# A change to a kernel

A Trainium2 kernel in Tile. Each change is traced through the code before it is run; then its result is given, and at the end why.

## The inputs

From the reference program:

~~~python
D_MODEL = 1024
BATCH = 1
SEQ = 1024
DEPTH = 1
DEC_BATCH = 8
DEC_SEQ = 1
PAST_LEN = 4096
PAGE_SIZE = 128
GDN_HEADS = 8
GDN_DK = 128
GDN_DV = 128
GDN_CONV = 4
GDN_CHUNK = 64
GDN_QK = GDN_HEADS * GDN_DK
GDN_V = GDN_HEADS * GDN_DV
GDN_CONV_CH = 2 * GDN_QK + GDN_V
SWA_Q_HEADS = 16
SWA_KV_HEADS = 4
SWA_GROUP = SWA_Q_HEADS // SWA_KV_HEADS
SWA_HD = 64
SWA_Q = SWA_Q_HEADS * SWA_HD
SWA_KV = SWA_KV_HEADS * SWA_HD
WINDOW = 128
D_FF = 2816
FFN_CONV = 3
IN_WIDTHS = (GDN_CONV_CH, GDN_V, GDN_HEADS, GDN_HEADS, SWA_Q, SWA_KV, SWA_KV, D_MODEL, D_MODEL)
IN_WIDTH = GDN_CONV_CH + GDN_V + 2 * GDN_HEADS + SWA_Q + 2 * SWA_KV + 2 * D_MODEL
EPS = 1e-6
kernel_name = "hybrid_gdn_swa_convffn_adaln_step"
_drawn_inputs = setup_inputs
def setup_inputs(seed: int = 0) -> dict:
    key = jax.random.key(seed)
    ks = jax.random.split(key, 32)
    f32 = jnp.float32
    D = D_MODEL
    def nrm(k, shape, s=1.0):
        return jax.random.normal(k, shape, f32) * s
    dt = jnp.exp(jax.random.uniform(ks[12], (DEPTH, GDN_HEADS), f32, math.log(1e-3), math.log(1e-1)))
    return {
        'x_prompt': nrm(ks[0], (BATCH, SEQ, D)),
        'x_sample': nrm(ks[1], (DEC_BATCH, DEC_SEQ, D)),
        'c_prompt': nrm(ks[2], (BATCH, D)),
        'c_sample': nrm(ks[3], (DEC_BATCH, D)),
        'state_gdn_S': nrm(ks[4], (DEPTH, DEC_BATCH, GDN_HEADS, GDN_DK, GDN_DV), 0.1),
        'state_gdn_conv': nrm(ks[5], (DEPTH, DEC_BATCH, GDN_CONV - 1, GDN_CONV_CH)),
        'cache_swa_k': nrm(ks[6], (DEPTH, DEC_BATCH, WINDOW, SWA_KV_HEADS, SWA_HD)),
        'cache_swa_v': nrm(ks[7], (DEPTH, DEC_BATCH, WINDOW, SWA_KV_HEADS, SWA_HD)),
        'state_ffn_conv': nrm(ks[8], (DEPTH, DEC_BATCH, FFN_CONV - 1, D_FF)),
        'w_mod': nrm(ks[9], (DEPTH, D, 6 * D), 0.5 * D ** -0.5),
        'b_mod': nrm(ks[10], (DEPTH, 6 * D), 0.02),
        'norm1_w': 1.0 + nrm(ks[11], (DEPTH, D), 0.05),
        'norm2_w': 1.0 + nrm(ks[13], (DEPTH, D), 0.05),
        'w_in': nrm(ks[14], (DEPTH, D, IN_WIDTH), D ** -0.5),
        'gdn_conv_w': nrm(ks[15], (DEPTH, GDN_CONV, GDN_CONV_CH), GDN_CONV ** -0.5),
        'gdn_a_log': jnp.log(jax.random.uniform(ks[16], (DEPTH, GDN_HEADS), f32, 1.0, 16.0)),
        'gdn_dt_bias': dt + jnp.log(-jnp.expm1(-dt)),
        'gdn_onorm_w': 1.0 + nrm(ks[17], (DEPTH, GDN_DV), 0.05),
        'w_gdn_out': nrm(ks[18], (DEPTH, GDN_V, D), GDN_V ** -0.5),
        'swa_sinks': nrm(ks[19], (DEPTH, SWA_Q_HEADS)),
        'w_swa_out': nrm(ks[20], (DEPTH, SWA_Q, D), SWA_Q ** -0.5),
        'w_o': nrm(ks[21], (DEPTH, D, D), D ** -0.5),
        'w_ffn_gate': nrm(ks[22], (DEPTH, D, D_FF), D ** -0.5),
        'w_ffn_up': nrm(ks[23], (DEPTH, D, D_FF), D ** -0.5),
        'ffn_conv_w': nrm(ks[24], (DEPTH, FFN_CONV, D_FF), FFN_CONV ** -0.5),
        'ffn_conv_b': nrm(ks[25], (DEPTH, D_FF), 0.02),
        'w_ffn_down': nrm(ks[26], (DEPTH, D_FF, D), D_FF ** -0.5),
        'final_norm_w': 1.0 + nrm(ks[27], (D,), 0.05),
    }
def setup_inputs(seed=0):
    import zlib
    import numpy as np
    out = dict(_drawn_inputs(seed))
    spreads = {}
    factors = {'gdn_onorm_w': 8.0, 'swa_sinks': 8.0, 'ffn_conv_b': 8.0}
    for name, (base, spread) in spreads.items():
        noise = np.random.default_rng([zlib.crc32(name.encode()), seed]).standard_normal(out[name].shape)
        drawn = base * np.exp(spread * noise) if base else spread * noise
        out[name] = __import__('jax').numpy.asarray(drawn.astype(out[name].dtype))
    for name, factor in factors.items():
        out[name] = (out[name] * factor).astype(out[name].dtype)
    return out
~~~

## The kernel

This version passes the check below. Parts that the changes do not touch are left out, as marked.

~~~python
from contextlib import ExitStack, nullcontext
from itertools import chain, islice
import concourse.bass as bass
import concourse.tile as tile
from concourse import mybir
from concourse.masks import make_identity
from concourse._compat import with_exitstack
F32 = mybir.dt.float32
F32R = mybir.dt.float32r
U32 = mybir.dt.uint32
AF = mybir.ActivationFunctionType
ALU = mybir.AluOpType
# ... lines 13 to 15 left out
P = 128
NP = 1024
NS = 8
NT = NP + NS
KC = 8
H = 8
NCH = 8
FT = 22
# ... lines 24 to 27 left out
QUARTERS = [(0, 256), (256, 256), (512, 260), (772, 260)]
HALF = [(0, 512), (512, 520)]
QW = 260
KEPT = {"ident", "ones", "mhalf", "phalf", "vecs", "fcw", "mT", "a2"}
COL_GATE, COL_BETA, COL_SQ = 3072, 4096, 4112
COL_SK, COL_SV, COL_GA, COL_GB = 5136, 5392, 5648, 6672
# ... lines 34 to 49 left out
class Step:
    def __init__(self, ctx, tc, I, O):
        self.ctx, self.tc, self.nc, self.I, self.O = ctx, tc, tc.nc, I, O
        self.cp = self.pool("cp", 1)
        self.dr = self.pool("dr", 1, DRAM)
        self.wctx, self.bctx = ExitStack(), ExitStack()
        self.b1 = self.pool("b1", 1, ctx=self.bctx, side="right")
        self.cp2 = self.pool("cp2", 1, ctx=self.wctx)
        self.where = self.pool("wp", 1, ctx=self.wctx), 2, 1
        self.pmm = self.pool("pmm", 2, PSUM)
        self.pmf = self.pool("pmf", 1, PSUM)
        self.mm, self.turn = [self.pmm], 0
        self.n, self.bufs = 0, {}
        self.lo_engine = None
        self.filler, self.ahead, self.fill_psum = iter(()), False, self.pmf
        self.steps, self.at, self.every = [], 0, 1
    def pool(self, name, bufs, space=None, ctx=None, side=None):
        kw = {} if space is None else {"space": space}
        if side:
            kw["side"] = side
        if space != DRAM:
            kw["reuse_waits"] = "tile"
        return (ctx or self.ctx).enter_context(self.tc.tile_pool(name=name, bufs=bufs, **kw))
    def t(self, pool, shape, tag, dt=F32, bufs=None):
        self.n += 1
        bufs = self.bufs.setdefault((id(pool), tag), bufs)
        kw = {} if bufs is None else {"bufs": bufs}
        return pool.tile(shape, dt, tag=tag, name=f"{tag}_{self.n}", **kw)
# ... lines 78 to 104 left out
    def split(self, hi, lo, x, eng=None):
        self.nc.scalar.activation(hi, x, AF.Copy)
        (eng or self.nc.vector).tensor_tensor(lo, x, hi.bitcast(F32), op=ALU.subtract)
    def load_split(self, pool, shape, src, tags, bufs, raws, home=None):
        raw = self.t(pool, shape, "raw", bufs=raws)
        self.w_load = self.nc.sync.dma_start(raw, src)
        hi, lo = (self.t(home or pool, shape, tag, F32R, bufs=None if home else bufs) for tag in tags)
        self.split(hi, lo, raw, self.lo_engine)
        return hi, lo
    def load_w(self, src, width=P, where=None, tags=("wh", "wl"), home=None):
        pool, bufs, raws = where or self.where
# ... lines 116 to 119 left out
        for _ in self.project_steps(*args, **kw):
# ... lines 121 to 140 left out
    def next_mm(self):
        self.turn = (self.turn + 1) % len(self.mm)
        return self.mm[self.turn]
    def mm3(self, ps, whi, wlo, xhi, xlo, first, last, **kw):
        mm = self.nc.tensor.matmul
        mm(ps, whi, xhi, start=first, stop=False, **kw)
        mm(ps, whi, xlo, start=False, stop=False, **kw)
        self.last_mm = mm(ps, wlo, xhi, start=False, stop=last, **kw).ins
# ... lines 149 to 151 left out
    def transpose(self, out, in_):
        p = in_.shape[0]
        self.nc.tensor.transpose(out, in_, self.ident[:p, :p])
    def vectors(self, pool, psum):
        nc, I = self.nc, self.I
        rows = self.t(pool, [P, 2, P], "pc")
# ... lines 158 to 166 left out
        ps = self.t(psum, [P, 512], "pt")
# ... lines 168 to 180 left out
        nc, I = self.nc, self.I
# ... lines 182 to 188 left out
        ps = self.t(psum, [P, KC, 9], "pt")
# ... lines 190 to 201 left out
        for lo in range(16, 48, 4):
# ... lines 203 to 205 left out
    def modulation(self, pool, psum, ptag, lo, tags, rtag):
        nc = self.nc
        ps = self.t(psum, [P, 512], ptag)
        w = self.I["w_mod"][0][:, lo * P:(lo + 4) * P].rearrange("(k p) c -> p k c", p=P)
        for k0 in range(0, KC, 4):
            ws = []
# ... lines 212 to 218 left out
        rows = self.t(pool, [P, 512], rtag)
        nc.vector.tensor_copy(rows, ps)
        ps = self.t(psum, [P, 4, 9], ptag)
# ... lines 222 to 241 left out
        lo, n = PARTS[t]
# ... lines 243 to 249 left out
    def modulate_part(self, pool, psum, t, xs, a, sh):
        nc = self.nc
        hi, lo = self.h[t]
# ... lines 253 to 273 left out
    def decays(self, pool, psum):
        nc, I = self.nc, self.I
        pool_, bufs, raws = self.where
# ... lines 277 to 281 left out
        for t, (lo, n) in enumerate(PARTS):
# ... lines 283 to 293 left out
        raw = self.t(pool, [P, 9, 16], "ko", bufs=1)
# ... lines 295 to 330 left out
        ps = self.t(self.pmf, [P, 512], "mm")
# ... lines 332 to 345 left out
        rows = self.t(pool, [64, 256], "ko", bufs=1)
# ... lines 347 to 358 left out
        nc, I = self.nc, self.I
# ... lines 360 to 370 left out
        self.first = self.first_head(pool)
# ... lines 372 to 378 left out
        mm, self.mm = self.mm, [self.pmm, self.pmm, self.pmf]
# ... lines 380 to 382 left out
        self.mm = mm
# ... lines 384 to 409 left out
        for _ in self.first:
# ... lines 411 to 415 left out
            self.conv_tile(pool, tile_, out, "raw")
# ... lines 417 to 436 left out
    def key_pair(self, pool, i, kx):
        nc = self.nc
        KH = [self.t(pool, [P, NP], "kh", F32R, bufs=2) for _ in range(2)]
        KL = [self.t(pool, [P, NP], "kl", F32R, bufs=2) for _ in range(2)]
        def k_out(t, ps):
            lo, n = PARTS[t]
            np_ = min(n, NP - lo)
            for s in range(2):
                a, b = slice(s * 64, s * 64 + 64), slice(64 - s * 64, 128 - s * 64)
                src = ps[a, :np_]
                hi = KH[s][a, lo:lo + np_]
# ... lines 448 to 458 left out
    def query_pair(self, pool, qt):
        nc = self.nc
        Qp = [self.t(pool, [P, NP], "qst", F32R, bufs=8) for _ in range(2)]
        def q_out(t, ps):
            lo, n = PARTS[t]
            np_ = min(n, NP - lo)
            for r in range(2):
                a, b = slice(r * 64, r * 64 + 64), slice(64 - r * 64, 128 - r * 64)
                hi = Qp[r][a, lo:lo + np_]
# ... lines 468 to 508 left out
        lo = max(0, n - 1) * P
# ... lines 510 to 555 left out
    def sample_cache(self, pool, psum, kx, vx):
        nc, I = self.nc, self.I
# ... lines 558 to 581 left out
        for hq in range(16):
            p, r, g = hq // 8, hq % 8, hq // 4
            src = self.qs[(hq % 2) * 64:(hq % 2) * 64 + 64, hq // 2, :]
            nc.vector.tensor_copy(qa[(g % 2) * 64:(g % 2) * 64 + 64, p, :, r], src)
        self.samples = kv, qa
    def sample_softmax(self, pool, psum):
        nc, I = self.nc, self.I
# ... lines 589 to 601 left out
        ps = self.t(self.pmf, [P, P], "mm")
# ... lines 603 to 605 left out
        for p in range(2):
            src = I["swa_sinks"][0][p * 8:p * 8 + 8].rearrange("(r o) -> r o", o=1)
# ... lines 608 to 614 left out
        nc.scalar.activation(pr, ps, AF.Exp, bias=sk[:, 3:4], accum_out=sk[:, 4:5])
# ... lines 616 to 618 left out
        ps = self.t(self.pmf, [P, P], "mm")
# ... lines 620 to 691 left out
        for _ in range(n):
# ... lines 693 to 695 left out
    def turn_rows(self, pool):
        nc, I = self.nc, self.I
        self.xT = self.t(self.dr, [KC, P, NT], "xT")
        def load(c):
            x = self.t(pool, [P, NP], "raw")
            w = min(P, NT - c)
            src = I["x_prompt"][0][c:c + P, :] if w == P else I["x_sample"].rearrange("b s d -> (b s) d")
            nc.sync.dma_start(x[:w], src)
            return x
        chunks = range(0, NT, P)
# ... lines 706 to 731 left out
    def delta_prepare(self, pool, psum, h):
        nc = self.nc
        K, Q, V = self.kqv[h]
        G = self.t(pool, [P, NCH, P], "G", bufs=1)
        rows = self.drow[h * NCH:(h + 1) * NCH]
# ... lines 737 to 743 left out
        for a, src in ((0, K), (1, Q)):
# ... lines 745 to 762 left out
        A = self.t(pool, [P, NCH, P], "A", bufs=2)
# ... lines 764 to 786 left out
    def delta_scan(self, pool, psum, h, prep):
        nc, sg = self.nc, self.sg
        (K, Qd, _), W = self.kqv[h], self.W
        _, kd, A, vn, n2, c1 = prep
        S = None
        self.steps, self.at, self.every = [], 0, 2
        def step(ins):
            if h + 2 >= H:
                self.steps.append(ins.ins)
# ... lines 796 to 924 left out
    def conv_states(self, pool, psum):
        nc, I = self.nc, self.I
# ... lines 927 to 929 left out
        for c0 in range(0, 24, 8):
            rows = self.t(pool, [24, NP], "vch")
# ... lines 932 to 953 left out
    def sample_delta(self):
        nc, I = self.nc, self.I
# ... lines 956 to 977 left out
        ps = self.t(self.psm, [P, 1], "mm")
# ... lines 979 to 997 left out
        rows = small(H, P, r=1)[:2 * NS]
        for h0 in (0, 4):
# ... lines 1000 to 1003 left out
            nc.scalar.copy(rows[:, h0:h0 + 4, :], ps)
            yield
        pks = self.t(self.psm, [P, H, NS, 2], "mm")
        for h in range(H):
            self.transpose(pks[:, h].rearrange("p b a -> p (b a)"), rows[:, h, :])
        yield
        pk, dl, o = small(H, NS, 2), small(H, NS), small(H, NS)
        nc.vector.tensor_tensor(pk, pks, bc(eg, 3, 2), op=ALU.mult)
        nc.vector.tensor_scalar_mul(dl, v, 0.5)
        nc.vector.tensor_tensor(dl, dl, pk[:, :, :, 0], op=ALU.subtract)
        nc.vector.tensor_tensor(dl, dl, beta, op=ALU.mult)
        yield
        ps = self.t(self.psm, [H * NS, P], "mm")
# ... lines 1017 to 1019 left out
        dlr = self.t(self.dr, [H, NS, P], "dlr")
# ... lines 1021 to 1023 left out
        nc.vector.tensor_tensor(o, o, pk[:, :, :, 1], op=ALU.add)
        nc.vector.tensor_tensor(pr, o, o, op=ALU.mult)
        yield
        ps = self.t(self.psm, [H * NS, 1], "mm")
# ... lines 1028 to 1033 left out
        nc.sync.dma_start(self.oa[:, :, NP:NT].rearrange("i p b -> p i b"), o)
        for h in range(H):
            if h % 4 == 0:
                yield
            db = self.t(self.b1, [P, KC, 384], "b1l0", F32R).bitcast(F32).rearrange("p k n -> p (k n)") if h == 0 else db
# ... lines 1039 to 1053 left out
    def rows_spread(self, dg, n):
        out = self.t(self.psm, [P, n], "mm")
        self.nc.tensor.matmul(out, self.ones[:n, :], dg[:n, :n], start=True, stop=True)
        return out
    def load_part(self, pool, src, t):
        lo, n = PARTS[t]
        hi = self.t(pool, [P, KC, n], f"b2h{t}", F32R, bufs=1)
        lw = self.t(pool, [P, KC, n], f"b2l{t}", F32R, bufs=1)
        raw = lw.bitcast(F32)
        for k in range(0, KC, 2):
            self.nc.sync.dma_start(raw[:, k:k + 2], src[k:k + 2, :, lo:lo + n].rearrange("k p n -> p k n"))
            self.split(hi[:, k:k + 2], lw[:, k:k + 2], raw[:, k:k + 2])
        return hi, lw
    def sigmoid(self, out, ps, th):
        self.nc.scalar.activation(th, ps, AF.Tanh, scale=0.5)
        self.nc.vector.tensor_scalar(out, th, 0.5, 0.5, op0=ALU.mult, op1=ALU.add)
    def weave(self, *streams):
        tc = self.tc
        p = end = tc.cur_priority
        for gen, start, step in streams:
            at = tc.cur_priority = p + start
            for _ in gen:
                if start < 10000:
                    end = max(end, tc.cur_priority)
                at += step
                tc.cur_priority = max(at, tc.cur_priority) if step == 1 else at
# ... lines 1080 to 1082 left out
    def later(self, f, by=1000000):
# ... lines 1084 to 1088 left out
    def gates(self):
        nc = self.nc
        self.sgb, self.sga = self.t(self.dr, [8, P, NT], "sgb"), self.t(self.dr, [8, P, NT], "sga")
        tiles = [(col + j * P, dst[j]) for col, dst in ((COL_GB, self.sgb), (COL_GA, self.sga)) for j in range(8)]
        load = lambda i: self.win(tiles[i][0], where=self.fill_where[i % len(self.fill_where)])
        ahead = None
        for i, (col, dst) in enumerate(tiles):
            w, ahead = ahead or load(i), None
            def out(t, ps):
                lo, n = PARTS[t]
                s = self.t(self.gt[0], [P, 384], self.gt[1], bufs={"gt": 2, "sgx": 3}.get(self.gt[1]))[:, :n]
                nc.scalar.activation(s, ps, AF.Tanh, scale=0.5)
                nc.gpsimd.tensor_scalar(s, s, 0.5, 0.5, op0=ALU.mult, op1=ALU.add)
                nc.sync.dma_start(dst[:, lo:lo + n], s)
            for t in range(3):
                for step in self.project_steps(w, self.h, out, (t,), self.fill_psum):
                    if self.ahead and ahead is None and i < 15:
                        ahead = load(i + 1)
                    yield
    def branches(self, pool, pool2):
        nc, I = self.nc, self.I
        ob = [self.load_part(pool2, self.ob, t) for t in range(3)]
        ub = [self.t(pool, [P, KC, n], f"t{t}", bufs=1) for t, (_, n) in enumerate(PARTS)]
        self.fill_where, self.gt, self.ahead, self.fill_psum = [self.where], (pool, "sgx"), True, None
        for _ in self.filler:
            pass
        samples = self.sample_delta()
        gate = lambda src, j, t: self.gate_part(pool, src[j][:, PARTS[t][0]:PARTS[t][0] + PARTS[t][1]], t)
        def yb_out(t, ps):
            nc.vector.tensor_tensor(ub[t][:, j, :], ps, gate(self.sgb, j, t), op=ALU.mult)
        def ya_out(t, ps):
# ... lines 1120 to 1123 left out
            for q, (lo, m) in enumerate(QUARTERS):
                c, e = max(lo, r0), min(lo + m, r0 + n)
                if c < e:
                    self.split(*(x[:, j, c - lo:e - lo] for x in self.mix[q]), u[:, c - r0:e - r0])
        for j in range(6):
            w = self.load_w(I["w_swa_out"][0][:, j * P:(j + 1) * P])
            for t in range(3):
                if j or t == 2:
                    with self.tc.issue_after(self.last_mm):
                        next(samples, None)
                self.project(w, ob, yb_out, (t,))
        w = [self.load_w(I["w_swa_out"][0][:, j * P:(j + 1) * P]) for j in (6, 7)]
        for _ in samples:
            pass
        oa = {}
        for t in range(3):
            for j in (6, 7):
                self.project(w[j - 6], ob, yb_out, (t,))
            oa[t] = self.load_part(pool2, self.oa, t)
        self.bctx.close()
        self.bm = self.pool("bm", 1, side="right")
        self.mix = [tuple(self.t(self.bm, [P, KC, QW], f"bm{x}{q}", F32R)[:, :, :n] for x in "hl")
                    for q, (_, n) in enumerate(QUARTERS)]
# ... lines 1147 to 1155 left out
    def gate_part(self, pool, src, t):
        s = self.t(pool, [P, 384], "sgx", bufs=3)[:, :PARTS[t][1]]
        self.nc.sync.dma_start(s, src)
        return s
    def pair_tiles(self, p):
        tags = ("bmh2", "bml2", "pk2", "pk3", "pk4", "pk5", "bmh3") if p else \
            ("bmh0", "bml0", "bmh1", "bml1", "pk6", "pk0", "pk1")
        return [self.room(tag, [P, KC, QW]) for tag in tags]
    def room(self, tag, shape):
        pool = self.bm if tag[0] == "b" else self.pk if int(tag[2]) < 4 else self.pk2
        return self.t(pool, shape, tag, F32R)
    def output_pass(self, pool, q):
        nc = self.nc
        lo, n = QUARTERS[q]
        x1 = self.x1[q // 2][:, :, lo - HALF[q // 2][0]:][:, :, :n]
        def add(t, ps):
            self.add_gated(t, ps, j, 16)
            sq = self.t(pool, [P, QW], "nsq" if j else "nss", bufs=2)[:, :n]
            if q == 3 and j > 4:
                nc.vector.tensor_tensor(sq, x1[:, j, :], x1[:, j, :], op=ALU.mult)
            else:
                nc.scalar.activation(sq, x1[:, j, :], AF.Square)
            if j == 0:
                self.squares[q] = [sq]
            elif j < 6:
                s = self.squares[q][0]
                nc.vector.tensor_tensor(s, s, sq, op=ALU.add)
            else:
                self.squares[q].append(sq)
        for j in range(8):
            if q == 0:
                self.wo.append(self.output_weights(j))
            nc.sync.dma_start(x1[:, j, :], self.xT[j][:, lo:lo + n])
            if q or j:
                self.project(self.wo[j], self.mix, add, parts=(q,), cols=QUARTERS)
            else:
                ps = self.t(self.next_mm(), [P, 512], "mm")[:, :n]
                (wh, wl), (xh, xl) = self.wo[0], self.mix[0]
                for i in range(3 * KC):
                    w, x, k = (wh, (xh, xl)[i % 2], i // 2) if i < 2 * KC else (wl, xh, i - 2 * KC)
                    nc.tensor.matmul(ps, w[:, k, :], x[:, k, :], start=i == 0, stop=i == 3 * KC - 1)
                add(0, ps)
            nc.sync.dma_start(self.x1d[j][:, lo:lo + n], x1[:, j, :])
            yield
    def output_weights(self, j):
        src = self.I["w_o"][0][:, j * P:(j + 1) * P]
        raw = self.t(self.pw, [P, NP], "raw", bufs=3)
        self.nc.sync.dma_start(raw.rearrange("p (k c) -> p k c", k=KC), src.rearrange("(k p) c -> p k c", p=P))
        if j in (0, 2):
            w = [self.t(self.pw, [P, NP], tag, F32R, bufs=1) for tag in (f"w{j}", f"w{j + 1}")]
        else:
            room = self.room(("pk0", "", "pk1", "pk2", "pk3", "pk4", "pk5")[j - 1], [P, KC * QW])
            w = room[:, :NP], room[:, NP:2 * NP]
        for c in (0, 512) if j == 0 else (slice(None),):
            c = c if j else slice(c, c + 512)
            self.split(*(x[:, c] for x in w), raw[:, c])
        return [x.rearrange("p (k c) -> p k c", k=KC) for x in w]
    def x1_cols(self, j, c, n):
        if len(self.x1) == 2:
            return self.x1[c // 512][:, j, c % 512:c % 512 + n]
        return self.x1[j][:, c:c + n]
    def add_gated(self, t, ps, j, m):
        nc = self.nc
        lo, n = QUARTERS[t]
        np_ = min(n, NP - lo)
        x = self.x1_cols(j, lo, n)
        nc.vector.scalar_tensor_tensor(x[:, :np_], ps[:, :np_], self.mT[:, m + j, 8:9], x[:, :np_],
                                       op0=ALU.mult, op1=ALU.add)
        if np_ < n:
            tmp = self.t(self.cp, [P, NS], "gtmp", bufs=2)
            nc.vector.tensor_tensor(tmp, ps[:, np_:n], self.mT[:, m + j, 0:8], op=ALU.mult)
            nc.vector.tensor_tensor(x[:, np_:n], x[:, np_:n], tmp, op=ALU.add)
    def second_norm(self, pool, psum, t):
        nc = self.nc
        sh = self.mT[:, 24:32, :]
        lo, n = QUARTERS[t]
        np_ = min(n, NP - lo)
        p = t // 2
        x = self.x1[p][:, :, lo - HALF[p][0]:][:, :, :n]
# ... lines 1235 to 1237 left out
        r = self.t(psum, [P, 512], "nr", bufs=1)
        ss = r[:, 384:388]
        sqs = self.squares[t]
        for c in range(nc_):
            w = min(P, n - c * P)
            for i, sq in enumerate(sqs):
# ... lines 1244 to 1253 left out
        self.norm_at.append(nc.tensor.matmul(r[:, :n], self.ones, dg.rearrange("p c i -> p (c i)")[:, :n],
                                             start=True, stop=True))
        yield
        for k0 in (0, 4):
            xk = x[:, k0:k0 + 4, :]
            nc.vector.tensor_tensor(xk, xk, bc(r[:, :n], 1, 4), op=ALU.mult)
            if np_ < n:
                xs = xk[:, :, np_:]
                nc.vector.tensor_tensor(xs, xs, self.a2[:, k0:k0 + 4, 0:8], op=ALU.mult)
                nc.vector.tensor_tensor(xs, xs, sh[:, k0:k0 + 4, 0:8], op=ALU.add)
            for k in range(4):
                nc.scalar.activation(xk[:, k, :np_], xk[:, k, :np_], AF.Identity, scale=self.a2[:, k0 + k, 8:9],
                                     bias=sh[:, k0 + k, 8:9])
            yield
    def operands(self, pool, p, stage):
        n = QUARTERS[2 * p][1]
        x1 = self.x1[p]
        a1, a2, b1, b2 = (x1[:, k:k + 4, c:c + n] for c in (0, n) for k in (0, 4))
# ... lines 1272 to 1274 left out
        if stage == 0:
            self.split(*ops[0], a1)
            yield
            self.split(*ops[1], a2)
            yield
            return
        d = self.t(pool, [P, 4, QW], "td", bufs=1)[:, :, :n]
        minus = lambda out, x, y: self.nc.vector.tensor_tensor(out, x, y, op=ALU.subtract)
        minus(a1, b1, a1)
        self.split(*ops[3], a1)
        yield
        minus(d, b2, a1)
        self.split(*ops[2], d)
        yield
        minus(b1, b2, b1)
        self.split(*ops[4], b1)
        yield
        minus(a2, a2, d)
        self.split(*ops[5], a2)
        yield
        self.split(*ops[6], b2)
        yield
    def ffn_states(self, pool, psum):
        nc, I = self.nc, self.I
        fcw = self.fcw
        src = I["state_ffn_conv"][0].rearrange("b j c -> (b j) c")
# ... lines 1301 to 1303 left out
        for c0 in range(0, FT, KC):
            m = min(KC, FT - c0)
            rows = self.t(self.pw, [16, NP], "raw", bufs=3)
            nc.sync.dma_start(rows[:, :m * P], src[:, c0 * P:(c0 + m) * P])
            tp = self.t(psum, [P, KC, 16], "wv", bufs=2)
            for c in range(m):
                self.transpose(tp[:, c, :], rows[:, c * P:(c + 1) * P])
# ... lines 1311 to 1318 left out
    def pair_weights(self, pool, w, f, eng=None):
        raw = []
        for k in (0, 512):
            raw.append(self.t(self.pw, [P, 4, 2 * P], "raw", bufs=3))
            self.nc.sync.dma_start(raw[-1], w[k:k + 512, f * P:(f + 2) * P].rearrange("(k p) c -> p k c", p=P))
        (a0, a1), (b0, b1) = ((r[:, :, :P], r[:, :, P:]) for r in raw)
        n = [0]
        def calc(x, y, op):
            s = self.t(self.pw, [P, 4, P], "ws", bufs=3)
            (eng or self.nc.gpsimd).tensor_tensor(s, x, y, op=op)
            return s
        def put(x):
            t = self.t(self.pw if n[0] < 4 else pool, [P, 2, 4, P], f"w{n[0]}", F32R, bufs=1)
            n[0] += 1
            self.split(t[:, 0], t[:, 1], x)
            return t[:, 0], t[:, 1]
        out = [put(a0), put(b0)]
        s1 = calc(a1, b1, ALU.add)
        s2 = calc(s1, a0, ALU.subtract)
        out += [put(s2), put(s1)]
        s3 = calc(a0, a1, ALU.subtract)
        s4 = calc(b0, s2, ALU.subtract)
        return out + [put(s3), put(b1), put(s4)]
    def pair_product(self, psum, w, pairs, evac, after={}):
        nc = self.nc
        bank = lambda pl, tag, n: self.t(pl, [P, 512], tag, bufs=2)[:, :n]
        width = [QUARTERS[2 * p][1] for p in range(2)]
        x, v, y, r = {}, {}, {}, {}
        def product(ps, p, i, first=True):
            (wh, wl), (xh, xl) = w[i], self.X[p][i]
            kw = {} if first else {"skip_group_check": True}
            with self.tc.issue_after(after[i].ins) if i in after else nullcontext():
                for k in range(4):
                    self.mm3(ps, wh[:, k, :], wl[:, k, :], xh[:, k, :], xl[:, k, :], first and k == 0, k == 3, **kw)
        def keep(p, i):
            self.turn = (self.turn + 1) % KC
            r[p, i] = self.copies[:, self.turn, :width[p]]
            nc.scalar.copy(r[p, i], x[p])
        for p in pairs:
            x[p] = bank(self.pmm, "mm", width[p])
            product(x[p], p, 0)
            keep(p, 0)
        for p in pairs:
            y[p] = bank(psum, "wy", width[p])
# ... lines 1363 to 1367 left out
        for p in pairs:
            v[p] = bank(psum, "wv", width[p])
# ... lines 1370 to 1380 left out
    def ffn_gate_up(self, pool, pool2, psum, f, w, first):
        nc, I = self.nc, self.I
        fcw = self.fcw
        z = [self.t(pool, [P, NT + 2], "fz", bufs=2) for _ in range(2)]
        for i in range(2):
            nc.gpsimd.memset(z[i][:, 0:2], 0.0)
        a = [self.act_tile(pool2) for _ in range(2)]
        done = {}
        def gate(p, i, q, ps, r):
            lo, n = QUARTERS[2 * p + q]
            zq = z[i][:, 2 + lo:2 + lo + n]
            if r is None:
# ... lines 1393 to 1395 left out
            done[p, i] = done.get((p, i), 0) + 1
            if done[p, i] == 2:
                conv(p, i)
        def conv(p, i):
            c, n = HALF[p]
# ... lines 1401 to 1403 left out
            nc.vector.tensor_scalar(ai[:, c:e], zi[:, 2 + c:2 + e], col(2), col(3), op0=ALU.mult, op1=ALU.add)
            for j in (0, 1):
                nc.vector.scalar_tensor_tensor(ai[:, c:e], zi[:, j + c:j + e], col(j), ai[:, c:e],
                                               op0=ALU.mult, op1=ALU.add)
            if p:
                nc.gpsimd.tensor_copy(self.fzl[:, f + i, :], zi[:, NP:NP + 10])
                nc.vector.scalar_tensor_tensor(ai[:, NP:], zi[:, 2 + NP:], col(2), self.fsp[:, f + i, :],
                                               op0=ALU.mult, op1=ALU.add)
            th = zi[:, c:c + n]
            nc.scalar.activation(th, ai[:, c:c + n], AF.Tanh)
            nc.vector.scalar_tensor_tensor(ai[:, c:c + n], th, 1.0, ai[:, c:c + n], op0=ALU.add, op1=ALU.mult)
        if first:
            ss, r = self.norm_at
            self.pair_product(psum, w, (0,), gate, {2: ss, 4: r})
        self.pair_product(psum, w, (1,) if first else (0, 1), gate)
        w = self.pair_weights(pool, I["w_ffn_up"][0], f, nc.vector if first else None)
        def up(p, i, q, ps, r):
            lo, n = QUARTERS[2 * p + q]
            aq = a[i][:, lo:lo + n]
            if r is not None:
                nc.vector.tensor_tensor(r, ps, r, op=ALU.add)
# ... lines 1425 to 1488 stand in the diff
            m = min(4, FT - c0)
            tp = self.t(psum, [10, 4, P], "wv", bufs=2)
            for c in range(m):
                self.transpose(tp[:, c, :], self.fzl[:, c0 + c, :])
            zr = self.t(self.pw, [10, 4 * P], "ws", bufs=3)
            nc.vector.tensor_copy(zr[:, :m * P], tp[:, :m].rearrange("r c i -> r (c i)"))
            nc.sync.dma_start(self.O[10][0, 0][:, c0 * P:(c0 + m) * P], zr[0:2, :m * P])
            nc.sync.dma_start(self.O[11][0][:, 1, c0 * P:(c0 + m) * P], zr[2:10, :m * P])
    def norm_rows(self, pool, psum, chunks):
        nc, I = self.nc, self.I
        if not self.fw:
            self.fw = self.t(pool, [P, NP], "fw", bufs=1)
            nc.sync.dma_start(self.fw, I["final_norm_w"].unsqueeze(0).broadcast_to([P, NP]))
        m, w = len(chunks), min(P, NT - chunks[0])
        ss = self.t(pool, [P, 6, 2], "yss", bufs=2)[:w]
        tiles, ys = [], [self.t(self.pw, [P, NP], "raw", bufs=3)[:w] for _ in chunks]
        squares = {3: (0, 0), 6: (4, 1), 7: (7, 2)} if m > 1 else {3: (0, 0), 7: (4, 1)}
        for j in range(8):
# ... lines 1507 to 1513 stand in the diff
                    sq = self.t(self.pw, [P, 4, P], "ws", bufs=3)[:w, :j + 1 - a]
                    nc.scalar.activation(sq, ps[:, a % 4:j % 4 + 1, :], AF.Square, accum_out=ss[:, i, n:n + 1])
            if j == 6 and m > 1:
# ... lines 1517 to 1523 stand in the diff
            nc.vector.scalar_tensor_tensor(ss[:, 3, :], ss[:, 2, :], 1.0 / NP, ss[:, 0, :], op0=ALU.mult, op1=ALU.add)
        else:
            nc.vector.tensor_tensor(ss[:, 2, :1], ss[:, 0, :1], ss[:, 1, :1], op=ALU.add)
            nc.vector.tensor_scalar(ss[:, 3, :1], ss[:, 2, :1], 1.0 / NP, EPS, op0=ALU.mult, op1=ALU.add)
        self.power(ss[:, 4, :m], ss[:, 3, :m], self.mhalf)
        for n, (c, y) in enumerate(zip(chunks, ys)):
# ... lines 1530 to 1536 stand in the diff
                else:
                    nc.vector.scalar_tensor_tensor(y[:, s], tiles[q][n].rearrange("p k i -> p (k i)"), r,
                                                   self.fw[:w, s], op0=ALU.mult, op1=ALU.mult)
                    if m > 1:
                        nc.sync.dma_start(dst[:, s], y[:, s])
            if m == 1:
                nc.sync.dma_start(dst, y)
        yield
    def second_half(self):
        nc, S = self.nc, ExitStack
        with S() as c:
            self.pk, self.pw, self.pk2 = (self.pool(name, 1, ctx=c) for name in ("pk", "pw", "pk2"))
            self.where = self.pw, 1, 3
# ... lines 1550 to 1556 stand in the diff
                    xl = self.pool("xl", 1, ctx=left)
                    self.x1 = [self.t(pl, [P, KC, n], "x1") for pl, (_, n) in zip((xl, xr), HALF)]
                    self.x1d = self.t(self.dr, [KC, P, NT], "x1d")
                    self.squares, self.X, self.wo = {}, {}, []
                    norm = lambda q: self.second_norm(xr, psum, q)
                    self.weave((chain(*(self.output_pass(xr, q) for q in range(4))), 0, 1),
                               (self.ffn_states(xr, psum), 300, 30),
                               (chain(norm(0), self.operands(xr, 0, 0)), 250, 10),
                               (chain(norm(1), self.operands(xr, 0, 1)), 490, 20),
                               (chain(norm(2), self.operands(xr, 1, 0)), 730, 120))
                with S() as left:
                    pool = self.pool("pf", 1, ctx=left)
                    w = self.pair_weights(pool, self.I["w_ffn_gate"][0], 0, nc.vector)
                    last, ops = norm(3), self.operands(xr, 1, 1)
                    self.weave((chain(islice(last, 3), islice(ops, 1), last, ops), -100, 1))
                    right.close()
                    xp = self.pool("xj", 1, ctx=c, side="right")
                    xj = [self.t(xp, [P, NT], f"x1_{j}") for j in range(2)]
# ... lines 1575 to 1585 stand in the diff
            x1 = {j: self.t(pool, [P, NT], f"x1_{j}") for j in (5, 6, 7, 2, 3, 4)}
            self.x1 = xj + [x1[j] for j in range(2, 8)]
            self.fw = None
            self.ffn_down(pool, psum)
    def run(self):
        S, nc = ExitStack, self.nc
        self.constants()
        with S() as ca:
            with S() as c:
                pool, psum = self.pool("p2", 1, ctx=c), self.pool("q2", 1, PSUM, ctx=c)
                for tag, bufs in dict(qst=8, raw=2, kh=2, kl=2, E=3, obt=2, pp=2, pc=2, o=2).items():
# ... lines 1597 to 1600 left out
                for lo in (8, 12, 0, 4):
                    self.modulation(pool, psum, "sc", lo, (("qst", 8),), "mrows")
                    if lo == 8:
                        self.junk = self.t(pool, [P, NP], "vch", bufs=1)
                        xs = self.norm_part(pool, self.load_rows(pool, 0, ("raw", "raw", "V")))
                    if lo == 12:
                        self.a1 = self.norm_scale("a1", 8, self.n1w)
                        self.early = [self.win(COL_SK)]
                    if lo == 0:
                        self.early.append(self.win(COL_SQ))
                with self.tc.issue_after(self.mod_load.ins):
                    self.xs = {1: self.load_rows(pool, 1, ["qst"] * 3)}
                    self.junk = self.t(pool, [P, NP], "qst", bufs=8)
                    self.early.append(self.win(COL_SV, tags=("wmh", "wml"), home=pool))
                    self.early.append(self.win(COL_SQ + P, tags=("obt", "obt"), home=pool))
                self.xs[2] = self.load_rows(pool, 2, ("raw", "raw", "V"))
                self.modulate_part(pool, psum, 0, xs, self.a1, 0)
# ... lines 1618 to 1623 left out
            with S() as c:
# ... lines 1625 to 1630 left out
                for h in range(H):
                    if h + 2 == H:
                        self.fill_where, self.fill_psum = [self.fill_side, self.where], None
                        self.mm = [self.pmm, self.pmm, self.pmf]
# ... lines 1635 to 1637 left out
                    if h + 2 < H:
                        streams[1:1] = [(self.head_projections(pa, pool, h), 500, 100)]
                        streams.append((self.pieces(3), 10000, 100))
                    else:
                        streams[1:1] = [(self.delta_gate(pa, pool, h), 500, 1)]
                        streams.append((self.head_projections(pa, pool, h), 600, 100))
                    if h + 1 < H:
                        streams.append((self.delta_prepare(pool, psum, h + 1), 250, 1))
                    if h + 2 == H:
                        streams.append((self.last_rows(pa), 700, 50))
                    self.weave(*streams)
                    self.steps = []
            self.a2 = self.norm_scale("a2", 32, self.n2w)
        with S() as c:
            pool2, pool = self.pool("p6b", 1, ctx=c), self.pool("p6", 1, ctx=c)
            self.psm, more = self.pool("qs", 2, PSUM, ctx=c), self.pool("qb", 2, PSUM, ctx=c)
            mm, self.mm = self.mm, [self.pmm, self.pmm, self.pmf, more, more]
            self.branches(pool, pool2)
            self.mm = mm
# ... lines 1657 to 1662 left out
_INS = ['x_prompt', 'x_sample', 'c_prompt', 'c_sample', 'state_gdn_S', 'state_gdn_conv', 'cache_swa_k',
        'cache_swa_v', 'state_ffn_conv', 'w_mod', 'b_mod', 'norm1_w', 'norm2_w', 'w_in', 'gdn_conv_w',
        'gdn_a_log', 'gdn_dt_bias', 'gdn_onorm_w', 'w_gdn_out', 'swa_sinks', 'w_swa_out', 'w_o',
        'w_ffn_gate', 'w_ffn_up', 'ffn_conv_w', 'ffn_conv_b', 'w_ffn_down', 'final_norm_w']
# ... lines 1667 to 1672 left out
def kernel(**inputs):
# ... lines 1674 to 1680 left out
    for name in _INS:
        a = _np.ascontiguousarray(inputs[name])
        arrays[f"in_{name}_dram"] = a
        ins[name] = nc.dram_tensor(f"in_{name}_dram", a.shape, _mybir.dt.from_np(a.dtype), kind="ExternalInput").ap()
    for i, (shape, dtype) in enumerate(_OUTS):
        dt = _mybir.dt.from_np(_np.dtype(dtype))
        outs.append(nc.dram_tensor(f"out_{i}_dram", shape, dt, kind="ExternalOutput").ap())
# ... lines 1688 to 1691 left out
~~~

## The check

Each version is built for the chip and then run in the instruction-level simulator with its race detector on. The run must end, and the outputs must be finite and agree with the reference within bounds. A version can fail by a data race, a semaphore race, a deadlock, NaN or inf, wrong values, a read of memory that it has not written, or a refusal by the build. The simulator fills memory that was never written with NaN and refuses most reads of bytes that still belong to an earlier tile. Tile gives a tile its slot at its first write; tiles of one tag take their slots in the order in which the code first writes them, while other ready work may be reordered; a deadlock over slots is found when the kernel is built.

## Change 1, to the kernel above

~~~diff
--- before.py
+++ after.py
@@ -1425,64 +1425,117 @@
                 ps = r
             nc.vector.tensor_tensor(aq, aq, ps, op=ALU.mult)
             done[p, i] += 1
-            if done[p, i] == 4:
-                c, n = HALF[p]
-                nc.sync.dma_start(self.act[f + i][:, c:c + n], a[i][:, c:c + n])
+            if done[p, 0] == done[p, 1] == 4:
+                self.act_operands(p, f // 2, a)
+        self.down_weights(f // 2)
         self.pair_product(psum, w, (0, 1), up)
+    def act_operands(self, p, g, a):
+        nc = self.nc
+        c, n = HALF[p][0], QUARTERS[2 * p][1]
+        (a1, b1), (a2, b2) = ((x[:, c:c + n], x[:, c + n:c + 2 * n]) for x in a)
+        x2, x3, x4, x5 = (self.temps[:, i * QW:i * QW + n] for i in range(4))
+        minus = lambda out, x, y: nc.gpsimd.tensor_tensor(out, x, y, op=ALU.subtract)
+        minus(x3, b1, a1)
+        minus(x2, b2, x3)
+        minus(x4, b2, b1)
+        minus(x5, a2, x2)
+        dst = lambda i: self.xd[i, g][:, c // 2:c // 2 + n]
+        for i, x in ((0, a1), (1, a2), (6, b2)):
+            nc.sync.dma_start(dst(i), x)
+        nc.sync.dma_start(self.xd[2:6, g, :, c // 2:c // 2 + n].rearrange("i p n -> p i n"),
+                          self.temps[:, :4 * QW].rearrange("p (i n) -> p i n", i=4)[:, :, :n])
+    def down_weights(self, g):
+        nc = self.nc
+        w = self.temps[:, 4 * QW:4 * QW + NP].rearrange("p (r h c) -> p r h c", r=2, h=2)
+        (a0, a1), (b0, b1) = ((w[:, r, h] for h in range(2)) for r in range(2))
+        for c in (0, 256):
+            for r in range(2):
+                src = self.I["w_ffn_down"][0][(2 * g + r) * P:(2 * g + r + 1) * P, :]
+                nc.sync.dma_start(w[:, r], src.rearrange("p (h c) -> p h c", h=2)[:, :, c:c + 256])
+            for out, x, y, op in ((b1, a1, b1, ALU.add), (a1, a0, a1, ALU.subtract), (a0, b1, a0, ALU.subtract),
+                                  (b0, b0, a0, ALU.subtract)):
+                nc.gpsimd.tensor_tensor(out, x, y, op=op)
+            for r in range(2):
+                nc.sync.dma_start(self.wd2[r, :, g, :, c:c + 256].rearrange("h p c -> p h c"), w[:, r])
     def act_tile(self, pool):
         return self.t(pool, [P, NT], "fa", bufs=2)
     def ffn_down(self, pool, psum):
         nc, I = self.nc, self.I
-        turn = 6
-        rooms = [(self.pk if i < 4 else self.pk2, f"pk{i}") for i in range(7)] + [None], \
-            [(self.bm, f"bm{x}{t}") for t in range(4) for x in "hl"][:7] + [(pool, "dy")]
-        def room(i, f, n):
-            if not rooms[i][f % 8]:
-                return [self.t(self.pw, [P, n], tag, F32R, bufs=1) for tag in ("w0", "w1")]
-            pl, tag = rooms[i][f % 8]
-            t = self.t(pl, [P, KC, QW], tag, F32R).rearrange("p k n -> p (k n)")
-            return t[:, 0:n], t[:, n:2 * n]
-        for f0, f1 in ((0, 4), (4, 8), (8, 12), (12, 16), (16, 18), (18, FT)):
-            fs = range(f0, f1)
-            ws, acts = [], []
-            for f in fs:
-                raw = self.t(self.pw, [P, NP], "raw", bufs=3)
-                nc.sync.dma_start(raw, I["w_ffn_down"][0][f * P:(f + 1) * P, :])
-                ws.append(room(0, f, NP))
-                self.split(*ws[-1], raw)
-                if f % 2 == 0:
-                    raws = self.t(self.bm, [P, KC, QW], "bml3", F32R).bitcast(F32).rearrange("p k n -> p (k n)")
-                raw = raws[:, f % 2 * NT:f % 2 * NT + NT]
-                nc.sync.dma_start(raw, self.act[f])
-                acts.append(room(1, f, NT))
-                self.split(*acts[-1], raw)
-                if f == 0:
-                    for j in range(2, 8):
-                        nc.scalar.dma_start(self.x1[j], self.x1d[j])
-            last = f1 == FT
-            if last:
-                self.ffn_rows(pool, psum)
-            order = [(j, t) for t in (2, 3, 0, 1) for j in range(8)] if last else \
-                [(j, t) for j in range(8) for t in range(4)]
-            for j, t in order:
-                c, n = QUARTERS[t]
-                if last:
-                    ps = self.t(self.next_mm(), [P, 512], "mm")[:, :n]
-                else:
-                    turn = (turn + 1) % 7
-                    pl, tag = ((self.pmm, "mm"), (psum, "wv"), (psum, "wy"), (self.pmf, "mm"))[turn % 4]
-                    ps = self.t(pl, [P, 512], tag, bufs=1 if pl is self.pmf else 2)[:, :n]
-                for i, ((wh, wl), (ah, al)) in enumerate(zip(ws, acts)):
-                    self.mm3(ps, wh[:, j * P:(j + 1) * P], wl[:, j * P:(j + 1) * P], ah[:, c:c + n], al[:, c:c + n],
-                             i == 0, i == len(acts) - 1)
-                self.add_gated(t, ps, j, 40)
-                if last and t == 1:
-                    rows = self.norm_rows(pool, psum, [2 * P, 3 * P]) if j == 0 else rows
-                    next(rows, None)
-                elif last and j == 7:
-                    for c in (2 * t * P, (2 * t + 1) * P) + ((NP,) if t == 3 else ()):
-                        for _ in self.norm_rows(pool, psum, [c]):
-                            pass
+        G = FT // 2
+        tags = ("bmh0", "bmh2", "bml0", "bml2", "bmh1", "pk2", "bml1", "pk3", "pk6", "pk4", "pk0", "pk5", "pk1", "bmh3",
+                "bml3")
+        order = (0, 2, 4, 5, 3, 6, 1)
+        home = {0: (0, 0), 2: (0, 1), 4: (1, 1), 5: (1, 0), 3: (1, 1), 6: (0, 1), 1: (0, 0)}
+        plain, mixed = {0: (0, 0), 1: (1, 0), 5: (1, 1)}, {2: (0, 0), 4: (0, 1), 6: (1, 0), 3: (1, 1)}
+        steps = [(i, g) for i in order for g in range(G)]
+        n = 2 * QW - 4
+        ready = {}
+        def fetch(s):
+            i, g = steps[s]
+            raw = self.t(self.pw, [P, n + 512], "raw", bufs=3) if s % 5 < 3 else self.t(pool, [P, n + 512], "dr", bufs=2)
+            if i in plain:
+                r, h = plain[i]
+                src = I["w_ffn_down"][0][(2 * g + r) * P:(2 * g + r + 1) * P, 512 * h:512 * h + 512]
+            else:
+                r, h = mixed[i]
+                src = self.wd2[r, h, g]
+            nc.sync.dma_start(raw[:, n:], src)
+            nc.sync.dma_start(raw[:, :n], self.xd[i, g])
+            room = self.room(tags[s % 15], [P, KC * QW])
+            hi, lo = room[:, :n + 512], room[:, n + 512:2 * (n + 512)]
+            self.split(hi, lo, raw)
+            ready[s] = hi, lo
+            if s == 2:
+                for j in (2, 3, 4, 5, 6, 7):
+                    nc.scalar.dma_start(self.x1[j], self.x1d[j])
+        def step(s, ps, p, j, first, last):
+            hi, lo = ready[s]
+            x, w = slice(256 * p, 256 * p + 256 + 4 * p), slice(n + j * P, n + j * P + P)
+            kw = {} if first else {"skip_group_check": True}
+            self.mm3(ps, hi[:, w], lo[:, w], hi[:, x], lo[:, x], first, last, **kw)
+        def banks():
+            tiles = [(self.pmm, "mm"), (psum, "wv"), (psum, "wy"), (self.pmm, "mm"), (psum, "wv"), (psum, "wy"),
+                     (self.pmf, "mm"), (psum, "nr")]
+            return {(p, j): self.t(*pt_, bufs=1 if k > 5 else 2) for k, ((p, j), pt_) in
+                    enumerate(((pj, (pl, [P, 512], tag)) for pj, (pl, tag) in
+                               zip(((p, j) for j in range(4) for p in range(2)), tiles)))}
+        def take(ps, i, p, j):
+            d, q = home[i]
+            t = 2 * p + q
+            self.add_gated(t, ps[:, :QUARTERS[t][1]], j + 4 * d, 40)
+        ahead, done = 14, 0
+        for s in range(len(steps) - G):
+            i, g = steps[s]
+            while done < min(s + ahead, len(steps)):
+                fetch(done)
+                done += 1
+            if g == 0 and i in (0, 3):
+                b = banks()
+            for (p, j), ps in b.items():
+                step(s, ps[:, :256 + 4 * p], p, j, g == 0 and i in (0, 3), g == G - 1)
+                if g == G - 1:
+                    take(ps, i, p, j)
+        while done < len(steps):
+            fetch(done)
+            done += 1
+        self.ffn_rows(pool, psum)
+        tail = self.norm_rows(pool, psum, [0, P])
+        chunks = [2 * P, 3 * P, 7 * P, NP, 4 * P, 5 * P, 6 * P]
+        for k, (p, j) in enumerate((p, j) for p in (1, 0) for j in range(4)):
+            ps = self.t(*((self.pmm, [P, 512], "mm"), (self.pmf, [P, 512], "mm"))[k % 3 == 2], bufs=1 if k % 3 == 2 else 2)
+            for g in range(G):
+                step(len(steps) - G + g, ps[:, :256 + 4 * p], p, j, g == 0, g == G - 1)
+            take(ps, 1, p, j)
+            if k < 7:
+                for _ in self.norm_rows(pool, psum, chunks[k:k + 1]):
+                    pass
+            if k > 2:
+                next(tail, None)
+            if k == 3:
+                for _ in range(3):
+                    next(tail)
+        for _ in tail:
+            pass
     def ffn_rows(self, pool, psum):
         nc = self.nc
         for c0 in range(0, FT, 4):
@@ -1507,7 +1560,7 @@
             if j % 4 == 0:
                 tiles.append([self.t(psum, [P, 4, P], "wy" if j else "wv", bufs=2)[:w] for _ in chunks])
             for c, ps in zip(chunks, tiles[-1]):
-                self.transpose(ps[:, j % 4, :], self.x1_cols(j, c, w))
+                self.transpose(ps[:, j % 4, :], self.x1_cols((j + 4) % 8, c, w))
             if j in squares:
                 a, i = squares[j]
                 for n, ps in enumerate(tiles[-1]):
@@ -1517,7 +1570,7 @@
                 nc.vector.tensor_tensor(ss[:, 0, :], ss[:, 0, :], ss[:, 1, :], op=ALU.add)
                 nc.vector.tensor_scalar(ss[:, 0, :], ss[:, 0, :], 1.0 / NP, EPS, op0=ALU.mult, op1=ALU.add)
                 for ps, y in zip(tiles[0], ys):
-                    nc.vector.tensor_tensor(y[:, :512], ps.rearrange("p k i -> p (k i)"), self.fw[:w, :512], op=ALU.mult)
+                    nc.vector.tensor_tensor(y[:, 512:], ps.rearrange("p k i -> p (k i)"), self.fw[:w, 512:], op=ALU.mult)
             if j < 7:
                 yield
         if m > 1:
@@ -1530,7 +1583,7 @@
             r = ss[:, 4, n:n + 1]
             dst = self.O[0][0][c:c + P, :] if c < NP else self.O[1].rearrange("b s d -> (b s) d")
             for q in (0, 1):
-                s = slice(512 * q, 512 * q + 512)
+                s = slice(512 - 512 * q, 1024 - 512 * q)
                 if m > 1 and q == 0:
                     nc.scalar.activation(y[:, s], y[:, s], AF.Copy, scale=r)
                     nc.scalar.dma_start(dst[:, s], y[:, s])
@@ -1550,7 +1603,8 @@
             psum = self.pool("q7", 1, PSUM, ctx=c)
             self.fzl = self.t(self.pk, [P, FT, 10], "fzl")
             self.fsp = self.t(self.pk, [P, FT, NS], "fsp")
-            self.act = self.t(self.dr, [FT, P, NT], "act")
+            self.xd = self.t(self.dr, [7, FT // 2, P, NT // 2], "xd")
+            self.wd2 = self.t(self.dr, [2, 2, FT // 2, P, 512], "wd2")
             with S() as right:
                 xr = self.pool("xr", 1, ctx=right, side="right")
                 with S() as left:
@@ -1575,11 +1629,11 @@
                     with S() as right2:
                         pool2 = self.pool("pa", 1, ctx=right2, side="right")
                         self.copies = self.t(self.bm, [P, KC, QW], "bml3", F32R).bitcast(F32)
+                        self.temps = self.t(pool2, [P, KC * QW], "r")
                         for f in range(0, FT, 2):
                             if f == 2:
                                 for j in range(2):
                                     nc.sync.dma_start(xj[j], self.x1d[j])
-                                self.copies = self.t(pool2, [P, KC, QW], "r")
                             self.ffn_gate_up(pool, pool2, psum, f,
                                              w if f == 0 else self.pair_weights(pool, self.I["w_ffn_gate"][0], f), f == 0)
             pool = self.pool("pd", 1, ctx=c)
~~~

### Trace

1. The hunks, in diff order.
 - `up` now calls `act_operands(p, f // 2, a)` when both counts reach 4. It writes `self.temps` columns 0 to 1039 and DRAM `xd`. `down_weights` uses `temps` columns 1040 to 2063 and DRAM `wd2`.
 - `ffn_down` is rewritten: 77 steps (7 products, 11 pairs), raw tags "raw" (3) and "dr" (2), 15 operand rooms, eight PSUM banks, and a tail that interleaves `norm_rows` generators.
 - `norm_rows` takes `x1_cols((j + 4) % 8, ...)` and swaps the halves of `y` and `fw`.
 - `act` is replaced by `xd` [7,11,P,516] and `wd2` [2,2,11,P,512].
 - `copies` stays in "bml3"; `temps` takes tag "r" of `pool2`.

2. `act_operands`. For p=0: c=0, n=256; for p=1: c=512, n=260. `a1,b1` are the two quarters of the first row block and `a2,b2` those of the second. These are tuples built inside the generator, so x is bound at each turn. x3=b1-a1, x2=b2-x3, x4=b2-b1, x5=a2-x2. Stores go to columns c//2 = 0..255 and 256..515, which fits 516. The slots 0,1,6 and 2:6 cover all seven. GpSimd touches SBUF only, as the Trainium skill's PSUM page requires. Closed by `dst`.

3. `temps` width: KC*QW = 2080 columns; 4*260 + 1024 = 2064. It fits. The size of tag "r" is what `copies` had there before.

4. `down_weights`, the names. `(a0, a1), (b0, b1) = ((w[:, r, h] for h in range(2)) for r in range(2))`. Are the inner items bound per r? The inner items are generators, not tuples. The outer unpacking pulls both inner generators, and runs the outer one to its end, before either inner one is consumed. Both then read the shared r, which is 1. So a0 and b0 are both w[:,1,0], and a1 and b1 are both w[:,1,1].
 With V0, V1 for the two halves of row block 1: b1 = V1+V1 = 2V1; a1 = V0-2V1 (same bytes); a0 = V0-2V1-V0 = -2V1; b0 = b0-a0 on the same bytes = 0. `wd2[0]` gets the untouched row block 0, `wd2[1]` gets 0 and V0-2V1. The intended values are S2, S3, S4, S1. Four of the seven products use wrong weights. Finite, but wrong: a certain fault once the kernel runs.

5. The intended algebra. Products in order 0,2,4,5 accumulate in one set of banks: P1, then +P6, then +P7, then -P4, taken into (0,0),(0,1),(1,1),(1,0). Then 3,6 start anew: P5 into (1,1), +P3 into (0,1). Product 1 goes to (0,0). This matches the seven-product scheme, so only step 4 spoils the values.

6. Rooms. n = 516, so one step holds 1028 columns hi and 1028 lo: 2056 of 2080. At step s, fetches reach s+13, whose tag is that of s-2. The matmuls of s-2 are already written in code, so no cycle. At s=65 all 77 fetches are out, and steps 66 to 76 occupy eleven different rooms. Raw: of each five steps three use "raw" and two use "dr", each split directly after loading. Closed by `s % 15` and `ahead, done = 14, 0`.

7. PSUM in the main loop. `banks()` takes pmm twice, "wv" twice, "wy" twice, pmf once, "nr" once: eight banks, one each. The second `banks()` at i=3 follows the takes of product 5 in code. `ffn_rows` asks for "wv" after the last takes of product 6. Closed. N of 256 or 260 fp32 fits one 2 KiB bank.

8. Which data the tail's normalisation uses. Product 1 updates only quarter 0 of each half: p=1 columns 512 to 771, p=0 columns 0 to 255. Chunks 2P, 3P, 7P, NP are untouched by it; at k=3 all p=1 blocks are done, so 4P, 5P, 6P at k=4..6 are right. `tail` for [0, P] starts at k=3 with x1 blocks 4..7, which product 1 does not alter. Block 0 is read at k=4 after its take. Data order holds.

9. Slots in the tail. Can the open generator `tail` hold what the others need?
 - `tail` has m=2, so `tiles.append([self.t(psum, ..., "wy" if j else "wv", bufs=2) ... for _ in chunks])` takes both "wv" slots at j=0.
 - At k=3: chunk NP is normalised completely, then `next(tail, None)` and three more `next(tail)`. The generator has passed j=0,1,2,3. Both "wv" slots are written and held.
 - The last reader of these tiles is under `if j == 6 and m > 1:`, namely `for ps, y in zip(tiles[0], ys): nc.vector.tensor_tensor(y[:, 512:], ps..., self.fw...)`.
 - One `next` comes at each of k=4, 5, 6, giving j=4, 5, 6. So that reader is written at the end of k=6.
 - At k=4, before j=4, `norm_rows(pool, psum, [4P])` runs to its end. Its j=0 transpose first-writes a new "wv" tile. Both slots belong to `tail`, so it must wait for the reader of k=6.

10. Could that reader simply be scheduled early? It depends on the `tail` transposes of j=0..3 and on `fw`, which are available. But it is also the first write of the tail's `y`, a "raw" tile of `self.pw`: `ys = [self.t(self.pw, [P, NP], "raw", bufs=3)...]` is only a name until then. The printed lines show no earlier write of these tiles for m=2; the square pass writes "ws" and `ss`.
 Tiles of one tag are first written in code order. The "raw" order here is: y of 4P (k=4), y of 5P (k=5), y of 6P (k=6), then the two y of `tail`. The y of 4P is computed from `tiles[q][n]`, that is from its own "wv" and "wy" tiles.
 So: y of `tail` waits for its turn after y of 4P; y of 4P waits for the transposes into its "wv" tile; that tile waits for a "wv" slot; the slot waits for the write of `tail`'s y. The cycle closes. That "raw" has three buffers does not help, since the order, not the count, blocks.

11. Is part of the cycle hidden? Lines 1507 to 1513 and 1530 to 1536 are partly unseen. The visible pieces still fix the link: the `j == 6` lines read `tiles[0]`, and for m=1 no other source than the transposes can give `y`. The old code opened its m=2 generator only among matmuls into "mm" tiles, with no other `norm_rows` in between, so the cycle is new.

12. The rest. `y` halves swap consistently: blocks 4..7 come first, into columns 512..1023, and `s = slice(512 - 512 * q, 1024 - 512 * q)` follows. "raw" grows by 4 columns, 48 bytes over three slots before any padding; the total cannot be formed. "dr" (2*4112 = 8224 bytes) replaces "dy" (8320). `copies` in "bml3" is released before step 14 takes that tag, by Tile's tracking.

13. Weighing. Two faults stand: the late-bound r in `down_weights`, which gives wrong values on every run, and the slot cycle over "wv" and "raw" at k=4..6, which arises while the kernel is scheduled. A slot cycle is found at the build, before any value exists, so it is met first. The forecast is a deadlock; had the scheduler escaped it, wrong values would follow.

Verdict before the run: it deadlocks (chance of passing: 2 in 100).

### Result

The version deadlocked.

~~~text
DeadlockException: Deadlock detected!
Tile wv_3029_23677 (needed by I-23678, InstMatmult from kernel.py::154) is waiting for a slot of tag 'wv' of pool 'q7' (bufs=2); all of that tag's slots are held by wv_3022_23626, wv_3023_23627.
Tile wy_3034_23698 (needed by I-23700, InstMatmult from kernel.py::154) is waiting for a slot of tag 'wy' of pool 'q7' (bufs=2); all of that tag's slots are held by wy_3031_23684, wy_3033_23697.
If the tiles on a line above must be live at the same time, raise bufs= for their tag or give some of them another tag.
  line 1742, in kernel: with _tile.TileContext(nc, schedule_with_timeline_sim=True) as tc:
~~~

## Trying a fix

Steps 9 and 10 hold. `wv_3022` and `wv_3023` belong to the open `tail`, `wv_3029` to chunk 4P; `wy_3031` (4P) and `wy_3033` (`tail`) likewise block `wy_3034`. Opening `tail` after chunk 6P ends the overlap. Step 4's shared `r` is mended too.

~~~diff
--- before.py
+++ after.py
@@ -1448,5 +1448,5 @@
         nc = self.nc
         w = self.temps[:, 4 * QW:4 * QW + NP].rearrange("p (r h c) -> p r h c", r=2, h=2)
-        (a0, a1), (b0, b1) = ((w[:, r, h] for h in range(2)) for r in range(2))
+        (a0, a1), (b0, b1) = ([w[:, r, h] for h in range(2)] for r in range(2))
         for c in (0, 256):
             for r in range(2):
@@ -1530,8 +1530,6 @@
                 for _ in self.norm_rows(pool, psum, chunks[k:k + 1]):
                     pass
-            if k > 2:
-                next(tail, None)
-            if k == 3:
-                for _ in range(3):
+            if k == 6:
+                for _ in range(7):
                     next(tail)
         for _ in tail:
~~~

All seven single chunks are written before `tail` asks for a slot. Its seven turns at k=6 read blocks 4 to 7, then 0, 1 and 2, all taken by then; block 3 follows k=7. Lists bind `r` at once, so the four mixed weights match their slots. The widened "raw" tiles might still overrun SBUF, and the seven-product rounding is untested, but both look less likely than a pass. Chance of passing: 77 in 100.

The patched version stopped with an error in the simulator.

~~~text
RuntimeError: Attempt to read from psum tensor mm_2820_21267 but that data is in the middle of an accumulation group. 
~~~

### A second try, on top of the first

The first fault is gone: the build passed, and a fault that the deadlock hid now shows. The message says that `mm_2820_21267` is read in mid-group. Counted back from `wv_3022`, 2820 is the first tile of the first `banks()`, for p=0, j=0; its first reader is `take`. In `step`, `kw` is empty only at g=0, so `start` opens the group under the check while the `stop` of g=10 carries `skip_group_check=True` and likely never closes it. `pair_product` keeps one setting for a whole product. A repair can do the same: no skip throughout products 0 and 3, which open the banks, and 1, whose tail tiles show the same slip; the skip stays for 2, 4, 5 and 6, which add to closed groups. The cause lies in `kw`.

~~~diff
--- before.py
+++ after.py
@@ -1492,5 +1492,5 @@
             hi, lo = ready[s]
             x, w = slice(256 * p, 256 * p + 256 + 4 * p), slice(n + j * P, n + j * P + P)
-            kw = {} if first else {"skip_group_check": True}
+            kw = {} if steps[s][0] in (0, 1, 3) else {"skip_group_check": True}
             self.mm3(ps, hi[:, w], lo[:, w], hi[:, x], lo[:, x], first, last, **kw)
         def banks():
~~~

Each opening product now starts and stops its group under one setting, so `take` reads a closed group; the later products add with the skip, as `pair_product` does. Eight groups are open at once, but each has its own bank. More matmuls now come under the check, and the values have not been compared yet, so the seven-product signs and rounding remain the risk. The algebra holds when recounted, which favours a pass. Chance of passing: 85 in 100.

The patched version passed the check.

The run confirms both repairs together; the lists of `down_weights` were not tested alone, and the patched version was not run on a chip. The patch cures the deadlock but gives up the spread of `tail` over k=3 to 6: seven turns now stand at k=6. The `kw` edit changes no `start` or `stop`, only how the check follows them, and it brings more matmuls under it.

## Why change 1 failed

A suspended generator keeps its slots until its last reads are scheduled, and such a read can itself wait for its turn in the first-write order of the tag that it fills. That order is the stated rule for tiles of one tag. Before the change the two-chunk generator advanced only between matmuls into "mm" tiles, with no single chunk in between.

The second fault has its own rule: the matmul that stops a checked accumulation group must be under the check like the one that started it, or the simulator refuses the next read. The runs bear this out, though the patch put the matmuls between the first and the last under the check as well, so they do not single out the stopping one. The replaced `ffn_down` passed no `skip_group_check`, so its groups opened and closed alike. The Trainium skill's PSUM page says that setting `last_mm` has no observable effect on hardware, so this slip concerns the simulator's record of the group.

On a chip. The build stops while the instructions are being ordered, so no program exists and nothing reaches a chip.

The trace in hindsight. The forecast of a deadlock was right, and steps 9 and 10 decided it. Step 9 foresaw the "wv" line but not the dependent "wy" line, and the message does not print step 10's "raw" link. Step 11 calls lines 1507 to 1513 and 1530 to 1536 partly unseen, but the hunks print all seven lines of each, and they bear its conclusion out. Steps 5 and 7 passed over the `kw` of `step`. Step 13's claim that wrong values would follow without the deadlock is therefore false: the first run past the build stopped at a PSUM read, with the weights already mended. Step 4's fault was never run by itself; the patched version builds lists there.

To carry over. When a generator that holds every slot of a PSUM tag is suspended while other calls use that tag, check that its releasing read can be scheduled before them, including the first-write order of the tile which that read fills. When a matmul under the group check starts an accumulation group, see that the matmul that stops it is under the check too.
